# A change to a kernel

A Trainium2 kernel in raw Bass. Each change is traced through the code before it is run; then its result is given, and at the end why.

## The inputs

From the reference program:

~~~python
D_MODEL = 1024
BATCH = 1
SEQ = 1024
DEPTH = 1
N_BRANCHES = 4
BRANCH_WIDTH = D_MODEL // 4
RMS_EPS = 1e-6
CONV_WIDTH = 4
GLA_HEADS = 4
GLA_DV = BRANCH_WIDTH // GLA_HEADS
GLA_DK = GLA_DV // 2
GLA_RANK = 16
GLA_GATE_NORM = 16.0
GLA_CHUNK = 64
GLA_QK_W = GLA_HEADS * GLA_DK
GLA_V_W = GLA_HEADS * GLA_DV
LRU_WIDTH = BRANCH_WIDTH
LRU_BLOCKS = 4
LRU_C = 8.0
DIFF_HEADS = 4
DIFF_DV = BRANCH_WIDTH // DIFF_HEADS
DIFF_DH = DIFF_DV // 2
DIFF_QK_W = DIFF_HEADS * 2 * DIFF_DH
DIFF_V_W = DIFF_HEADS * DIFF_DV
Q_BLOCK = 128
GDN_HEADS = 4
GDN_DK = BRANCH_WIDTH // GDN_HEADS
GDN_DV = BRANCH_WIDTH // GDN_HEADS
GDN_CHUNK = 64
GDN_QK_W = GDN_HEADS * GDN_DK
GDN_V_W = GDN_HEADS * GDN_DV
IN_SPLITS = (GLA_QK_W, GLA_QK_W, GLA_V_W, GLA_V_W, 2 * GLA_RANK,
             LRU_WIDTH, LRU_WIDTH,
             DIFF_QK_W, DIFF_QK_W, DIFF_V_W,
             2 * GDN_QK_W + GDN_V_W, GDN_V_W, 4 * GDN_HEADS)
D_IN = sum(IN_SPLITS)
MEM_LEN = 256
XATTN_HEADS = 4
TOP_K = 2
~~~

The reference program's inputs, by name, type and shape:

~~~text
x: float32 [1, 1024, 1024]
mem: float32 [1, 256, 1024]
mix_norm: float32 [1, 1024]
w_in: float32 [1, 1024, 3120]
gla_lr_up: float32 [1, 2, 16, 128]
gla_lr_bias: float32 [1, 2, 128]
gla_norm: float32 [1, 64]
lru_conv_w: float32 [1, 4, 256]
lru_conv_b: float32 [1, 256]
lru_w_a: float32 [1, 2, 4, 64, 64]
lru_b_a: float32 [1, 2, 256]
lru_w_x: float32 [1, 2, 4, 64, 64]
lru_b_x: float32 [1, 2, 256]
lru_lambda: float32 [1, 2, 256]
diff_lq1: float32 [1, 32]
diff_lk1: float32 [1, 32]
diff_lq2: float32 [1, 32]
diff_lk2: float32 [1, 32]
diff_norm: float32 [1, 64]
gdn_conv_w: float32 [1, 4, 768]
gdn_a_log: float32 [1, 2, 4]
gdn_dt_bias: float32 [1, 2, 4]
gdn_norm: float32 [1, 64]
merge_w: float32 [1, 4, 1024, 1024]
merge_b: float32 [1, 4, 1024]
branch_up: float32 [1, 4, 256, 1024]
mix_out: float32 [1, 1024, 1024]
xattn_norm: float32 [1, 1024]
mem_norm: float32 [1, 1024]
xattn_wq: float32 [1, 1024, 1024]
xattn_wkv: float32 [1, 1024, 2048]
xattn_wo: float32 [1, 1024, 1024]
moe_norm: float32 [1, 1024]
moe_w_group: float32 [1, 1024, 4]
moe_b_group: float32 [1, 4]
moe_w_expert: float32 [1, 1024, 32]
moe_b_expert: float32 [1, 32]
moe_w1: float32 [1, 32, 1024, 512]
moe_w3: float32 [1, 32, 1024, 512]
moe_w2: float32 [1, 32, 512, 1024]
final_norm: float32 [1024]
~~~

## The kernel

This version passes the check below. Parts that the changes do not touch are left out, as marked.

~~~python
import math
from contextlib import ExitStack
import concourse.bass as bass
from concourse import mybir
P = 128
T = 1024
D = 1024
KT = D // P
TT = T // P
NH = 4
WS = 256.0
GSCALE = 1 / 16
NLAND = 4
PSCALE = 16.0
# ... lines 15 to 51 left out
    def mark(self, *key):
        self.n += 1
        assert key not in self.found, (self.name, key)
        self.found[key] = self.n
        return self.sem, 1
    def at(self, *key):
        if self.known is None:
            return self.sem, 1
        return self.sem, self.known[self.name][key]
    def last(self):
        return self.sem, self.n
def plan_panels(A):
# ... lines 64 to 72 left out
    def tm(name):
# ... lines 74 to 112 left out
def plan_schedule(panels):
    order = []
    at = [0]
# ... lines 116 to 144 left out
        for step in between:
# ... lines 146 to 172 left out
        more = u + 1 < NH * TT
# ... lines 174 to 178 left out
    gdn = [("fin", "diff")] + [None] * 10 + [("fin_tr", "diff")] + [None] * 6
    gdn += [("gdn_conv", "nq"), ("gdn_scal",)] + [None] * 5 + [("gdn_silu", "nq")] + [None] * 3 + [("gdn_ss", "nq")] + [None] * 4
# ... lines 181 to 187 stand in the diff
    early = {at: [x for p in ps for x in inv(0, p)] for at, ps in early.items()}
    gdn += [("gdn_a", 0, 0), None]
# ... lines 190 to 199 stand in the diff
            if i in (0, 1) and part in (1, 3, 5):
                gdn += inv(1, 3 * i + part // 2)
            if part == 2 and i and i + 1 < TT:
                gdn += [("gdn_back", 1)] * (i == 2) + [("gdn_load", i + 1)]
    dense("nq", "nk", "nv", *merge(2), between=gdn)
    dense("nz", between=[("fin", "gdn")])
    order.extend([("fin_gate", "gdn"), ("fin_tr", "gdn")])
# ... lines 207 to 214 left out
    last = 2 * NH - 1
# ... lines 216 to 233 left out
def build(nc, A, out, known):
# ... lines 235 to 245 left out
    with ExitStack() as ctx:
        def sem(name):
            return ctx.enter_context(nc.semaphore(name))
        def counter(name):
            if name not in counters:
                counters[name] = Counter(sem(name), name, known)
            return counters[name]
        SB = ctx.enter_context(nc.sbuf_tensor("arena", [P, 52992], F32))
        PS = ctx.enter_context(nc.psum_tensor("psum", [P, 8, 512], F32))
        def f32(off, *shape):
            n = 1
            for s in shape:
                n *= s
            v = SB[:, off:off + n]
            if len(shape) == 2:
                v = v.rearrange("p (a b) -> p a b", b=shape[1])
            if len(shape) == 3:
                v = v.rearrange("p (a b c) -> p a b c", b=shape[1], c=shape[2])
            return v
        def f16(off, *shape):
            n = 1
            for s in shape:
                n *= s
            v = SB[:, off:off + n // 2].bitcast(F16)
            if len(shape) == 2:
                v = v.rearrange("p (a b) -> p a b", b=shape[1])
            if len(shape) == 3:
                v = v.rearrange("p (a b c) -> p a b c", b=shape[1], c=shape[2])
            return v
        at = [0]
        def take(n):
            at[0] += n
# ... lines 278 to 284 stand in the diff
        small = take(3840 - at[0])
        H = (f16(take(4096), KT, T), f16(take(4096), KT, T))
        H_OFF = at[0] - 8192
        MG_OFF = take(8192)
        merged = f32(MG_OFF, KT, T)
        YP_OFF = take(4096)
        Y = [(f16(YP_OFF + 2048 * s, 2, T), f16(YP_OFF + 2048 * s + 1024, 2, T)) for s in range(2)]
        LAND = [f32(take(512), 2, 256) for _ in range(NLAND)]
        W = [(f16(take(1280), 10, 256), f16(take(1280), 10, 256)) for _ in range(2)]
# ... lines 294 to 296 left out
        BR = take(0)
# ... lines 298 to 363 left out
        NQ = f32(BR, 2, T)
        NK = f32(BR + 2048, 2, T)
        NKT = f32(BR + 4096, TT, 256)
# ... lines 367 to 373 stand in the diff
        NLT = [[f32(o + 1024 * d, NH, P) for d in range(2)] for o in LQ_OFF]
        NQT = [[f32(o + 1024 * d + 512, NH, P) for d in range(2)] for o in LQ_OFF]
        NX, NY, NZ_ = ([f32(UN + 2048 + 1536 * d + 512 * j, NH, P) for d in range(2)] for j in range(3))
        NKE, NKD, NWK, NQD, NVN = ([f32(UN + 5120 + 1280 * d + 256 * j, 2, P) for d in range(2)] for j in range(5))
# ... lines 378 to 390 left out
        n_beta = scol(64)
        n_la = scol(64)
        n_t = [scol(64) for _ in range(4)]
        n_eg = scol(192)
        n_cd = scol(32)
        n_al = scol(8)
        n_tmp = scol(240)
        BETA = n_beta.rearrange("p (d c h) -> p d c h", d=2, c=TT)
        LAd = n_la.rearrange("p (d c h) -> p d c h", d=2, c=TT)
        EG = n_eg.rearrange("p (k d c h) -> p k d c h", k=3, d=2, c=TT)
        CD = n_cd.rearrange("p (d c t) -> p d c t", d=2, c=TT)
        FIN = {
            "gla": dict(o=GO, gate=GOGT, tmp=GTMP, row=R_GLAN, scale=1.0, times=1.0, y=1),
            "diff": dict(o=DO, gate=None, tmp=DTMP, row=R_DIFFN, scale=0.8 / PSCALE, times=PSCALE, y=0),
            "gdn": dict(o=NO, gate=NZT, tmp=NTMP, row=R_GDNN, scale=1.0, times=1.0, y=1),
# ... lines 406 to 423 left out
        SLOT = f32(o + 480, 2, TT)
# ... lines 425 to 453 left out
        def bc(ap, *shape):
            return ap.broadcast_to(list(shape))
        def heads(ap):
            return bc(ap.unsqueeze(2), P, NH, 64)
        def over(ap, n=NH):
            return bc(ap.unsqueeze(1), P, n, P)
# ... lines 460 to 565 left out
        def _(pe):
            for step in schedule:
                what = step[0]
                if what == "mm":
# ... lines 570 to 573 left out
                    bank = PS[:, n % 2, :]
# ... lines 575 to 586 left out
                    of = len(items) if kind[0] == "up" else len(items) // 4
# ... lines 588 to 653 left out
                elif what == "gla_s":
# ... lines 655 to 657 left out
                    cs = slice(c * P, c * P + P)
# ... lines 659 to 674 left out
                elif what == "gla_o":
# ... lines 676 to 678 left out
                    cs = slice(c * P, c * P + P)
                    bank = PS[:, 4 + i % 2, 0:256]
# ... lines 681 to 700 left out
                elif what == "diff_qk":
                    u = step[1]
                    h, qt = divmod(u, TT)
# ... lines 704 to 728 left out
                elif what == "diff_pv":
                    u = step[1]
                    h, qt = divmod(u, TT)
# ... lines 732 to 749 left out
                elif what == "gdn_tm":
# ... lines 751 to 753 left out
                    if s != "nq":
                        pe.wait_ge(*(v.at("norm", "nk") if s == "nk" else a.at("silu", "nv")))
                        for j in range(4):
                            pe.wait_ge(*(a.at("ln", "nk", j) if s == "nk" else a.at("tm", "nk", j)))
# ... lines 758 to 762 left out
                            tr.then_inc(*q.mark("tm", s, j))
# ... lines 764 to 771 left out
                elif what == "gdn_a":
# ... lines 773 to 775 left out
                    for d in range(2):
                        c = i if d == 0 else TT - 1 - i
                        cs = slice(c * P, c * P + P)
                        B0, B1, B2 = (PS[:, 2 + 3 * d + b, :].rearrange("p (h n) -> p h n", h=NH) for b in range(3))
                        if part == 0:
                            if i == 0 and d == 0:
                                pe.wait_ge(*counter("act_gdnp").at("tm", "nv", 3))
                                pe.wait_ge(*counter("act_gdnp").at("eg"))
                            pe.wait_ge(*po.at("tla", i, d))
                            if i:
                                pe.wait_ge(*a.at("dt", i - 1, d))
# ... lines 787 to 804 stand in the diff
                            for h in range(NH):
                                tr = nc.tensor.transpose(B1[:, h, :], NLT[s][0][:, h, :], ident)
                            tr.then_inc(*q.mark("l0", i))
                elif what == "gdn_c":
                    i, part = step[1:]
                    s = i % 2
                    q, v, a, po = (counter(f"{e}_gdn") for e in ("pe", "vec", "act", "pool"))
                    for d in range(2):
                        c = i if d == 0 else TT - 1 - i
                        B0, B1, B2 = (PS[:, 2 + 3 * d + b, :].rearrange("p (h n) -> p h n", h=NH) for b in range(3))
                        if part == 0:
# ... lines 816 to 818 left out
                            else:
                                pe.wait_ge(*v.at("qt", TT - 1, d))
                                pe.wait_ge(*a.at("diag", TT - 1, 0, 3))
                            pe.wait_ge(*po.at("lab", i, d))
                            for t in range(2):
                                mm = nc.tensor.matmul(B1[:, t, :], NWK[d][:, t, :], inc_b if d else inc_f, start=True, stop=True)
                            mm.then_inc(*q.mark("gbc", i, d))
                        if part in (0, 2):
                            if part == 0:
                                pe.wait_ge(*po.at("z", i, d))
# ... lines 829 to 839 stand in the diff
                                    mm = nc.tensor.matmul(B1[:, h, :], NZ_[d][:, h, :], NY[d][:, h, :], start=True, stop=True)
                                mm.then_inc(*q.mark("xy", i, d, lv))
# ... lines 842 to 851 stand in the diff
                                                      NKE[d][:, h // 2, (h % 2) * 64:(h % 2) * 64 + 64], NZ_[d][:, h, :],
                                                      start=True, stop=True)
                            mm.then_inc(*q.mark("wk", i, d))
                        elif part == 5:
                            for h in range(NH):
                                nc.tensor.matmul(PS[:, 3 + 3 * d, h * 64:h * 64 + 64], NZ_[d][:, h, :],
                                                 NVT[:, c, h * 64:h * 64 + 64], start=h == 0, stop=False)
                            pe.wait_ge(*a.at("wk", i, d))
                            if i:
                                pe.wait_ge(*v.at("state", i - 1, d))
                            else:
# ... lines 863 to 867 left out
                        elif part == 6:
# ... lines 869 to 873 left out
                            pe.wait_ge(*v.at("qd", i, d))
                            for t in range(2):
                                nc.tensor.matmul(PS[:, 2 + 3 * d, t * P:t * P + P], NQD[d][:, t, :], NS[d][:, t, :],
                                                 start=t == 0, stop=False)
                            for h in range(NH):
                                mm = nc.tensor.matmul(PS[:, 2 + 3 * d, h * 64:h * 64 + 64], NQT[s][d][:, h, :],
                                                      NVN[d].rearrange("p t n -> p (t n)")[:, h * 64:h * 64 + 64],
                                                      start=False, stop=h == NH - 1)
                            mm.then_inc(*q.mark("o", i, d))
                elif what == "xattn_s":
                    g = step[1]
# ... lines 885 to 999 left out
        def _(sp):
            for step in schedule:
# ... lines 1002 to 1019 left out
                elif step[0] == "diff_stack":
# ... lines 1021 to 1027 left out
                    for m in range(2):
                        rows_of = slice(64 * (h % 2) + 32 * m, 64 * (h % 2) + 32 * m + 32)
                        for j in range(4):
                            to = slice(32 * j, 32 * j + 32)
# ... lines 1032 to 1079 left out
        def _(act):
            S = nc.scalar
            for step in schedule:
# ... lines 1083 to 1092 left out
                elif what == "evac":
# ... lines 1094 to 1097 left out
                    bank = PS[:, n % 2, :]
# ... lines 1099 to 1302 left out
                elif what == "fin_tr":
# ... lines 1304 to 1308 left out
                    for ft in range(2):
                        act.wait_ge(*counter("pe_fin").at("tr", br, ft))
                        S.activation(Y[slot][0][:, ft, :], PS[:, 2 + 2 * ft:4 + 2 * ft, :].rearrange("p a b -> p (a b)"),
                                     ACT.Copy).then_inc(*a.mark("yhi", br, ft))
# ... lines 1313 to 1328 left out
                elif what == "diff_tr":
# ... lines 1330 to 1334 left out
                    S.activation(DAT[u % 2][0][:, 4 * r:4 * r + 4, :], PS[:, 6 + r, :].rearrange("p (k n) -> p k n", k=4), ACT.Copy,
                                 scale=PSCALE).then_inc(*a.mark("at", u, r))
                elif what == "diff_pv":
                    u = step[1]
                    h, qt = divmod(u, TT)
# ... lines 1340 to 1354 left out
                elif what == "gdn_ss":
                    s = step[1]
                    a, v, q = counter("act_gdnp"), counter("vec_gdnp"), counter("pe_gdn")
                    if s != "nv":
# ... lines 1359 to 1365 left out
                        S.activation(NSQ, NSQ, ACT.Exp, scale=-0.5, bias=lneighth if s == "nq" else 0.0).then_inc(*a.mark("rn", s))
                elif what == "gdn_tm":
                    s = step[1]
                    a, v, q = counter("act_gdnp"), counter("vec_gdnp"), counter("pe_gdn")
                    if s != "nq":
                        for j in range(4):
                            act.wait_ge(*q.at("tm", s, j))
                            S.activation((NKT if s == "nk" else NVT)[:, 2 * j:2 * j + 2, :],
                                         PS[:, 2 + j, :].rearrange("p (c n) -> p c n", c=2), ACT.Copy).then_inc(*a.mark("tm", s, j))
                elif what == "gdn_scal":
# ... lines 1376 to 1378 left out
                    for d in range(2):
                        S.activation(BETA[:, d], ba[:, 0, d], ACT.Sigmoid).then_inc(*a.mark("beta", d))
                    act.wait_ge(*v.at("nabs"))
                    S.activation(n_t[1], n_t[1], ACT.Exp).then_inc(*a.mark("e"))
                    S.activation(n_al, rows[:, R_ALOG:R_ALOG + 8], ACT.Exp).then_inc(*a.mark("al"))
                elif what == "gdn_gam":
                    a, v = counter("act_gdnp"), counter("vec_gdnp")
                    act.wait_ge(*counter("pe_gdn").at("gam"))
                    S.activation(n_eg, PS[:, 6, 0:192], ACT.Exp).then_inc(*a.mark("eg"))
                elif what == "gdn_a":
# ... lines 1389 to 1397 left out
                    elif part == 2:
                        for d in range(2):
                            act.wait_ge(*(v.at("lt", i, 1) if d else q.at("l0", i)))
                            for b in range(4):
                                bp = slice(32 * b, 32 * b + 32)
                                src = NLT[i % 2][1][bp] if d else PS[bp, 3, :].rearrange("p (h n) -> p h n", h=NH)
                                S.activation(GDIAG[i // 4][bp, 8 * (i % 4) + 4 * d:8 * (i % 4) + 4 * d + 4, :], src[:, :, bp], ACT.Copy)                                    .then_inc(*a.mark("diag", i, d, b))
                elif what == "gdn_c":
                    i, part = step[1:]
                    a, v, q = (counter(f"{e}_gdn") for e in ("act", "vec", "pe"))
                    for d in range(2):
                        c = i if d == 0 else TT - 1 - i
                        if part == 0:
                            act.wait_ge(*q.at("gbc", i, d))
                            if i < 2:
# ... lines 1413 to 1418 stand in the diff
                                .then_inc(*a.mark("wk", i, d))
                        elif part == 6 and i < 4:
                            act.wait_ge(*q.at("o", i, d))
                            S.activation(NO[:, c, :], PS[:, 2 + 3 * d, 0:256], ACT.Copy).then_inc(*a.mark("o", i, d))
                elif what == "gdn_out":
                    i = step[1]
                    act.wait_ge(*counter("vec_gdn").at("qt", i, 1))
                    S.dma_start(A["gdn_lq"][i], LQ[i % 2]).then_inc(lq_out[i % 2], 16)
                elif what == "gdn_ship":
                    b = step[1]
                    act.wait_ge(*counter("act_gdn").at("diag", 4 * b + 3, 1, 3))
                    S.dma_start(A["gdn_diag"][b].rearrange("u (p c) -> p u c", c=32), GDIAG[b]).then_inc(diag_out[b], 16)
                elif what == "gdn_read":
                    b = step[1]
                    act.wait_ge(diag_out[b], 16)
                    if b:
                        act.wait_ge(*counter("pe_gdn").at("qk", TT - 1, 1))
                    S.dma_start(NU[b].rearrange("p r c -> p (r c)"), A["gdn_diag"][b].rearrange("u (b f) -> (u b) f", b=4)).then_inc(diag_in[b], 16)
                elif what == "gdn_back":
                    b = step[1]
                    act.wait_ge(*counter("vec_gdn").at("inv", b))
                    for n, m in enumerate((NU[b], NUT[b])):
                        S.dma_start(A["gdn_inv"][b, n].rearrange("u (b f) -> (u b) f", b=4), m.rearrange("p r c -> p (r c)")).then_inc(inv_out[b], 16)
                elif what == "gdn_load":
                    i = step[1]
                    s = i % 2
                    q = counter("pe_gdn")
                    act.wait_ge(lq_out[s], 16 * TT // 2)
# ... lines 1447 to 1454 stand in the diff
                    for n in range(2):
                        S.dma_start(XZC[s][:, 8 * n:8 * n + 8, :],
                                    A["gdn_inv"][i // 4, n, 8 * (i % 4):8 * (i % 4) + 8].rearrange("u (p c) -> p u c", c=32)).then_inc(lq_in[s], 16)
                elif what == "x_again":
                    act.wait_ge(*counter("pe_fin").at("tr", "gdn", 1))
# ... lines 1460 to 1462 left out
                elif what == "merged_pair":
                    a = counter("act_pair")
                    for k in [step[1]]:
                        act.wait_ge(*counter("pool_merge").at(g_of["up", 3, k, 1]))
                        S.activation(MP[0][:, k, :], merged[:, k, :], ACT.Copy, scale=0.5 / WS).then_inc(*a.mark("merged", k))
# ... lines 1468 to 1471 left out
                elif what == "xattn_s":
                    g = step[1]
                    a, v, q = (counter(f"{e}_xattn") for e in ("act", "vec", "pe"))
                    for j in range(4):
# ... lines 1476 to 1478 left out
                        S.activation(XP[g % 2][:, j, :], PS[:, 2 + j // 2, (j % 2) * 256:(j % 2) * 256 + 256], ACT.Exp,
                                     scale=1 / 16, bias=x_mx[g % 2][:, j:j + 1], accum_out=x_l[g % 2][:, j:j + 1])\
                            .then_inc(*a.mark("p", g, j))
                elif what == "xattn_t":
                    g = step[1]
                    a, v, q = (counter(f"{e}_xattn") for e in ("act", "vec", "pe"))
                    for m in range(2):
# ... lines 1486 to 1488 left out
                        S.activation(XPT[g % 2][0][:, m, :], PS[:, 4 + m, :], ACT.Copy).then_inc(*a.mark("pt", g, m))
# ... lines 1490 to 1505 left out
            def silu(e):
                act.wait_ge(pe_a1, e + 1)
                after(act, vec_g, e)
                S.activation(SL, PS[:, 2, :], ACT.Silu, scale=1 / WS).then_inc(act_sl, 1)
            def x_copy(e, s):
                for half in range(2):
                    act.wait_ge(pe_xt, 2 * e + 1 + half)
                    S.activation(XT[s][0][:, 4 * half:4 * half + 4, :], PS[:, half, :].rearrange("p (k n) -> p k n", k=4),
                                 ACT.Copy).then_inc(act_xt, 1)
            def y_copy(e, s, n):
                after(act, y_out[s], 16 * n)
                for half in range(2):
                    act.wait_ge(pe_y, 2 * e + 1 + half)
                    S.activation(YB[s][:, half, :], PS[:, 5 + half, :], ACT.Copy, scale=1 / (WS * GSCALE)).then_inc(act_y, 1)
                act.wait_ge(act_y, 2 * e + 2)
                S.dma_start(YROWS[bass.ds(e * P, P), :], YB[s].rearrange("p a b -> p (a b)")).then_inc(y_out[s], 16)
            def g_copy(e):
                act.wait_ge(pe_gt, e + 1)
                S.activation(GUT[0], PS[:, 4, :].rearrange("p (k n) -> p k n", k=KE), ACT.Copy).then_inc(act_gt, 1)
# ... lines 1525 to 1560 left out
        def _(dve):
# ... lines 1562 to 1581 left out
            for step in schedule:
# ... lines 1583 to 1591 left out
                elif what == "evac":
# ... lines 1593 to 1596 left out
                    bank = PS[:, n % 2, :]
# ... lines 1598 to 1731 left out
                elif what == "gla_scan":
# ... lines 1733 to 1738 left out
                    for c in range(TT):
                        cs = slice(c * P, c * P + P)
# ... lines 1741 to 1753 left out
                elif what == "gla_mul":
# ... lines 1755 to 1761 left out
                    V.scalar_tensor_tensor(QT_, GQK[:, 0, :], 32 ** -0.5, TB, ALU.mult, ALU.mult).then_inc(*v.mark("qt", d))
                    for h in range(NH):
                        hp = slice(32 * h, 32 * h + 32)
# ... lines 1765 to 1811 left out
                        V.scalar_tensor_tensor(o3, o3, f["scale"], bc(gain.unsqueeze(1), P, 32, 64), ALU.mult, ALU.mult)\
# ... lines 1813 to 1843 left out
                elif what == "diff_qk":
                    u = step[1]
                    h, qt = divmod(u, TT)
# ... lines 1847 to 1908 left out
                elif what == "gdn_scal":
# ... lines 1910 to 1915 left out
                    for d in range(2):
                        V.tensor_tensor(t3[0][:, d], ba[:, 1, d], bc(dtb[:, d].unsqueeze(1), P, TT, NH), ALU.add).then_inc(*v.mark("a", d))
                    dve.wait_ge(*v.last())
                    V.tensor_scalar(n_t[2], n_t[0], -1.0, None, ALU.mult).then_inc(*v.mark("neg"))
                    dve.wait_ge(*v.last())
                    V.tensor_tensor(n_t[1], n_t[0], n_t[2], ALU.min).then_inc(*v.mark("nabs"))
                    dve.wait_ge(*a.at("e"))
                    log1p(n_t[1], n_t[2], n_t[3], n_la, v, "log1p")
                    V.scalar_tensor_tensor(n_t[0], n_t[0], 0.0, n_la, ALU.max, ALU.add).then_inc(*v.mark("sp"))
                    dve.wait_ge(*v.last())
                    dve.wait_ge(*a.at("al"))
                    for d in range(2):
                        V.scalar_tensor_tensor(LAd[:, d], t3[0][:, d], -1.0, bc(al[:, d].unsqueeze(1), P, TT, NH), ALU.mult, ALU.mult)\
                            .then_inc(*v.mark(*(("la",) if d else ("la0",))))
                elif what == "gdn_gam":
                    v, a = counter("vec_gdnp"), counter("act_gdnp")
                    dve.wait_ge(*a.at("eg"))
                    for par in range(2):
                        hp = slice(64 * par, 64 * par + 64)
                        V.tensor_copy(n_cd[hp, :].rearrange("p (a t) -> p a t", t=2),
                                      n_eg[hp, 128:192].rearrange("p (a t u) -> p a t u", t=2, u=2)[:, :, :, par])\
                            .then_inc(*v.mark("cd", par))
                elif what == "gdn_a":
# ... lines 1939 to 1941 left out
                    for d in range(2):
                        c = i if d == 0 else TT - 1 - i
                        B1, B2 = (PS[:, 3 + 3 * d + b, :].rearrange("p (h n) -> p h n", h=NH) for b in range(2))
                        if part == 1:
                            dve.wait_ge(*po.at("dts", i, d))
                            if i >= 2:
                                dve.wait_ge(*(a.at("diag", i - 2, 1, 3) if d else q.at("l0", i - 2)))
                            V.tensor_tensor(NLT[s][d], NQT[s][d], bc(BETA[:, d, c, :].unsqueeze(2), P, NH, P), ALU.mult)\
                                .then_inc(*v.mark("dt1", i, d))
                            dve.wait_ge(*v.last())
                            dve.wait_ge(*q.at("kk", i, d))
                            V.tensor_tensor(NLT[s][d], B1[:, :, :], NLT[s][d], ALU.mult).then_inc(*v.mark("lt", i, d))
                            dve.wait_ge(*q.at("qk", i, d))
                            V.tensor_tensor(NQT[s][d], B2[:, :, :], NQT[s][d], ALU.mult).then_inc(*v.mark("qt", i, d))
                elif what == "gdn_inv":
                    b, first_row, next_row = step[1:]
                    v = counter("vec_gdn")
                    U, UT = NU[b], NUT[b]
                    if first_row == 1:
                        dve.wait_ge(diag_in[b], 16)
                    for j in range(first_row, next_row):
                        n = 31 - j
                        part = n_tmp[:, 0:n * j].rearrange("p (r c) -> p r c", c=j)
                        V.tensor_tensor(part, bc(U[:, j + 1:32, j:j + 1], P, n, j), bc(U[:, j:j + 1, 0:j], P, n, j), ALU.mult)\
                            .then_inc(*v.mark("term", b, j))
                        dve.wait_ge(*v.last())
                        V.tensor_tensor(U[:, j + 1:32, 0:j], U[:, j + 1:32, 0:j], part, ALU.subtract).then_inc(*v.mark("row", b, j))
                        dve.wait_ge(*v.last())
                    if next_row == 31:
# ... lines 1971 to 1974 left out
                        for m in (U, UT):
                            V.memset(m.rearrange("p r c -> p (r c)")[:, ::33], 1.0).then_inc(*v.mark(*(("inv", b) if m is UT else ("one", b))))
                elif what == "gdn_c":
                    i, part = step[1:]
                    v, a, q, po = (counter(f"{e}_gdn") for e in ("vec", "act", "pe", "pool"))
# ... lines 1980 to 1995 stand in the diff
                        elif part == 5:
                            dve.wait_ge(*q.at("v", i, d))
                            V.tensor_tensor(NVN[d].rearrange("p t (u n) -> p (t u) n", u=2),
                                            PS[:, 3 + 3 * d, 0:256].rearrange("p (h n) -> p h n", h=NH), heads(BETA[:, d, c, :]),
                                            ALU.mult).then_inc(*v.mark("vn", i, d))
                        elif part == 6:
                            dve.wait_ge(*q.at("u", i, d))
                            V.tensor_tensor(NKE[d], PS[:, 4 + 3 * d, 0:256].rearrange("p (t n) -> p t n", t=2), over(bd64, 2), ALU.mult)\
# ... lines 2004 to 2030 left out
                elif what == "xattn_n":
                    g = step[1]
                    v, a, q = (counter(f"{e}_xattn") for e in ("vec", "act", "pe"))
                    for j in range(2):
# ... lines 2035 to 2037 left out
                        V.tensor_tensor(XP[g % 2][:, 2 * j:2 * j + 2, :], XP[g % 2][:, 2 * j:2 * j + 2, :],
                                        bc(x_l[g % 2][:, 2 * j:2 * j + 2].unsqueeze(2), P, 2, 256), ALU.mult).then_inc(*v.mark("pn", g, j))
# ... lines 2040 to 2066 left out
                then(V.tensor_tensor(dst, w, bc(r_wm.unsqueeze(2), P, TT, n), ALU.is_equal), key, "one")
# ... lines 2068 to 2091 left out
            then(V.tensor_tensor(r_a, r_o1, r_o2, ALU.add), "both")
# ... lines 2093 to 2110 left out
            then(V.scalar_tensor_tensor(r_pos, bc(K_E.unsqueeze(1), P, TT, NE), float(P), r_pos, ALU.mult, ALU.add), "slots")
# ... lines 2112 to 2114 left out
            slots = SLOT.rearrange("p k t -> p (k t)")
# ... lines 2116 to 2133 left out
            then(V.tensor_tensor(r_gs, r_gs, r_gm, ALU.mult), "sums")
# ... lines 2135 to 2199 left out
        def _(pool):
# ... lines 2201 to 2219 left out
            G.memset(nmask, 0.0).then_inc(*c.mark("nm0"))
# ... lines 2221 to 2230 left out
            pool.wait_ge(*c.last())
            for b in range(4):
# ... lines 2233 to 2241 stand in the diff
                    select(part, part, [[-2 * B, n], [0, B]], 0 if d else -B, 1, ALU.is_ge, 0.0, ("nm", d, lv, 1))
                    pool.wait_ge(*c.last())
                    select(part, part, [[2 * B, n], [0, B]], B - 1 if d else 2 * B - 1, -1, ALU.is_ge, 0.0, ("nm", d, lv, 2))
            for step in schedule:
                what = step[0]
                if what == "evac":
# ... lines 2248 to 2250 left out
                    if kind[0] == "up" and kind[1] != 1:
                        dst = merged[:, kind[2], kind[3] * 512:kind[3] * 512 + 512]
                        pool.wait_ge(*counter("vec_evac").at(n))
                        G.tensor_tensor(dst, dst, SG[2 + (gate_no[n] - 1) % 2], ALU.add).then_inc(*counter("pool_merge").mark(n))
                elif what == "lru_dir":
                    d, t = step[1:]
                    po = counter("pool_lru")
                    if d + t == 0:
                        pool.wait_ge(*c.at("zero_row"))
                        G.dma_start(YROWS[NE * P:, :].rearrange("(b p) d -> p b d", p=P),
                                    bc(ZERO_ROW.unsqueeze(1), P, NOV, D)).then_inc(spare_rows, 16)
# ... lines 2262 to 2279 left out
                elif what == "mm" and kind_of[gid[step[1], step[2]]] == ("nq", 0, 0) and step[3] == 0:
                    po = counter("pool_gdnp")
                    pool.wait_ge(*counter("pe_diff").at("tr", NH * TT - 1, 1))
                    pool.wait_ge(*counter("vec_diff").at("max", NH * TT - 1, 1))
                    G.memset(RAW[0][:, :, 0:2], 0.0).then_inc(*po.mark("pad0"))
# ... lines 2285 to 2311 stand in the diff
                    po, v, q, a = (counter(f"{e}_gdn") for e in ("pool", "vec", "pe", "act"))
                    if part == 0:
                        for d in range(2):
                            c_ = i if d == 0 else TT - 1 - i
                            if i == 0 and d == 0:
                                pool.wait_ge(*counter("vec_gdnp").at("cd", 1))
                                pool.wait_ge(*counter("act_gdnp").at("tm", "nv", 3))
                            if i:
                                pool.wait_ge(*q.at("seg", i - 1, d))
                            G.tensor_tensor(NX[d], over(inc_b if d else inc_f), bc(LAd[:, d, c_, :].unsqueeze(2), P, NH, P), ALU.mult)\
                                .then_inc(*po.mark("tla", i, d))
                    elif part == 1:
                        for d in range(2):
                            pool.wait_ge(*a.at("dt", i, d))
                            after(pool, lq_out[s], 16 * (i // 2))
                            G.tensor_tensor(NQT[s][d], NY[d], over(inc_b if d else inc_f), ALU.mult).then_inc(*po.mark("dts", i, d))
                elif what == "gdn_c":
# ... lines 2329 to 2331 left out
                    def spread(dst, of, d):
# ... lines 2333 to 2335 left out
                    if part == 0:
                        for d in range(2):
# ... lines 2338 to 2340 left out
                            spread(NX[d], d, d).then_inc(*po.mark("x", i, d))
                            spread(NZ_[d], 1 - d, d).then_inc(*po.mark("z", i, d))
                            if i == 0:
                                pool.wait_ge(diag_out[1], 16)
                            c_ = i if d == 0 else TT - 1 - i
                            G.tensor_copy(NWK[d].rearrange("p t (u n) -> p (t u) n", u=2), heads(LAd[:, d, c_, :]))\
                                .then_inc(*po.mark("lab", i, d))
                    elif part == 1:
                        for d in range(2):
                            c_ = i if d == 0 else TT - 1 - i
# ... lines 2351 to 2357 left out
                elif what == "norm_stats" and step[1] == "x2":
                    po = counter("pool_route")
                    pool.wait_ge(*counter("pool_merge").at(g_of["up", 3, KT - 1, 1]))
# ... lines 2361 to 2439 left out
~~~

## The check

Each version is built for the chip and then run in the instruction-level simulator with its race detector on. The run must end, and the outputs must be finite and agree with the reference within bounds. A version can fail by a data race, a semaphore race, a deadlock, NaN or inf, wrong values, a read of memory that it has not written, or a refusal by the build. The simulator fills memory that was never written with NaN and refuses most reads of bytes that still belong to an earlier tile. The race detector takes semaphore waits and drains, with what follows from them, as order. Queue order serves between TensorE's matmuls and transposes, except in the row-tile case below; on another engine it does not order a compute instruction's write after an earlier compute instruction's read, whatever the distance. It also counts as data races, when nothing orders them, two engines on one PSUM bank and 32-partition quadrant, reads included; two matmuls from different row tiles of one tiling mode into one bank and quadrant; and two Pool instructions in which different Q7 cores both read or both write the same 16 partitions, the cores being counted from each operand's start partition. A wait on an engine's compute instruction covers its earlier compute instructions. Most reads of SBUF or PSUM bytes last written under another tensor's name are refused, padding included.

## Change 1, to the kernel above

~~~diff
--- before.py
+++ after.py
@@ -181,7 +181,7 @@
     gdn += [("gdn_norm", "nq"), ("gdn_gam",)] + [None] * 4
     gdn += [("gdn_conv", "nk")] + [None] * 5 + [("gdn_silu", "nk")] + [None] * 3 + [("gdn_ss", "nk")] + [None] * 4
     gdn += [("gdn_norm", "nk")] + [None] * 2 + [("gdn_tm", "nk")] + [None] * 2
-    gdn += [("gdn_conv", "nv")] + [None] * 5 + [("gdn_silu", "nv")] + [None] * 3 + [("gdn_tm", "nv"), ("gdn_kb", 0)]
+    gdn += [("gdn_conv", "nv")] + [None] * 5 + [("gdn_silu", "nv")] + [None] * 3 + [("gdn_tm", "nv")]
     steps_of = ([(j, min(j + 3, 31)) for j in range(1, 31, 3)], [(j, j + 5) for j in range(1, 31, 5)])
     inv = lambda b, p: [("gdn_inv", b, *steps_of[b][p])]
     early = {(4, 1): (0,), (4, 2): (1, 2), (5, 0): (3,), (5, 1): (4,), (5, 2): (5,), (6, 0): (6,), (6, 1): (7,), (6, 2): (8, 9)}
@@ -190,10 +190,10 @@
     for i in range(TT):
         gdn += [("gdn_a", i, 1)] + early.get((i, 0), []) + [None]
         if i + 1 < TT:
-            gdn += [("gdn_a", i + 1, 0), ("gdn_kb", i + 1)]
-        gdn += early.get((i, 1), []) + [("gdn_a", i, 2), None] + early.get((i, 2), [])
+            gdn += [("gdn_a", i + 1, 0)]
+        gdn += early.get((i, 1), []) + [("gdn_a", i, 2)] + [("gdn_load", 0)] * (i == 7) + [None] + early.get((i, 2), [])
         gdn += [("gdn_out", i)] + [("gdn_ship", 0)] * (i == 3) + [("gdn_back", 0)] * (i == 6) + [None] + [("gdn_read", 0)] * (i == 3)
-    gdn += [("gdn_ship", 1), ("gdn_load", 0), ("gdn_load", 1), None, ("gdn_read", 1), None]
+    gdn += [("gdn_ship", 1), ("gdn_load", 1), ("gdn_read", 1)]
     for i in range(TT):
         for part in range(7):
             gdn += [("gdn_c", i, part)] + [None] * (1, 1, 1, 1, 1, 1, 0)[part]
@@ -278,7 +278,7 @@
             return at[0] - n
         ident, inc_f, inc_b, st_f, st_b, ones, bd64 = (f32(take(P), P) for _ in range(7))
         gla_bd = f32(take(256), 256)
-        nmask = f16(take(2 * P), 4, P)
+        nmask = f16(take(P), 2, P)
         blk_of = f32(take(4), 4)
         cols = f32(take(NCOLS), NCOLS)
         rows = f32(take(NROWS), NROWS)
@@ -367,7 +367,7 @@
         NVT = f32(BR + 6144, TT, 256)
         NO = f32(BR + 8192, TT, 256)
         NS = [f32(BR + 10240 + 256 * d, 2, P) for d in range(2)]
-        NKB = [f32(BR + 10752 + 512 * d, NH, P) for d in range(2)]
+        OFF = ((slice(64, P), slice(0, 64)), (slice(0, 64), slice(64, P)))
         UN = BR + 11776
         LQ_OFF = (UN, YP_OFF + 2048)
         LQ = [f32(o, 2048) for o in LQ_OFF]
@@ -787,18 +787,19 @@
                             nc.tensor.matmul(B0[:, :, :], st_f if d else st_b, NX[d], start=True, stop=True)\
                                 .then_inc(*q.mark("seg", i, d))
                         elif part == 1:
-                            pe.wait_ge(*po.at("kb", i, d, 1, 1))
                             if i:
                                 pe.wait_ge(*v.at("lt", i - 1, d))
                                 if d == 0:
                                     pe.wait_ge(*a.at("diag", i - 1, 0, 3))
                             for h in range(NH):
-                                mm = nc.tensor.matmul(B1[:, h, :], NKB[d][:, h, :], NK[:, h // 2, cs], start=True, stop=True)
+                                hp = slice(64 * (h % 2), 64 * (h % 2) + 64)
+                                mm = nc.tensor.matmul(B1[:, h, :], NK[hp, h // 2, cs], NK[hp, h // 2, cs], start=True, stop=True)
                             mm.then_inc(*q.mark("kk", i, d))
                             if i:
                                 pe.wait_ge(*v.at("qt", i - 1, d))
                             for h in range(NH):
-                                mm = nc.tensor.matmul(B2[:, h, :], NKB[d][:, h, :], NQ[:, h // 2, cs], start=True, stop=True)
+                                hp = slice(64 * (h % 2), 64 * (h % 2) + 64)
+                                mm = nc.tensor.matmul(B2[:, h, :], NK[hp, h // 2, cs], NQ[hp, h // 2, cs], start=True, stop=True)
                             mm.then_inc(*q.mark("qk", i, d))
                         elif d == 0:
                             pe.wait_ge(*v.at("lt", i, 0))
@@ -829,11 +830,13 @@
                             else:
                                 pe.wait_ge(*v.at("z", i, d, 5))
                             for h in range(NH):
-                                mm = nc.tensor.matmul(B0[:, h, :], NLT[s][d][:, h, :], NX[d][:, h, :], start=True, stop=True)
+                                rows_y, cols_y = (slice(None), slice(None)) if part == 0 else OFF[d]
+                                mm = nc.tensor.matmul(B0[rows_y, h, cols_y], NLT[s][d][cols_y, h, rows_y], NX[d][cols_y, h, cols_y],
+                                                      start=True, stop=True)
                             mm.then_inc(*q.mark("y", i, d, 5 + part // 2))
                         elif part in (1, 3):
                             lv = 5 + part // 2
-                            pe.wait_ge(*v.at("yn", i, d, lv))
+                            pe.wait_ge(*(v if lv == 5 else a).at("yn", i, d, lv))
                             if lv == 5:
                                 pe.wait_ge(*a.at("qd", i, d))
                                 for h in range(NH):
@@ -842,10 +845,12 @@
                                 if i:
                                     pe.wait_ge(*v.at("um", i - 1, d))
                             for h in range(NH):
-                                mm = nc.tensor.matmul(B2[:, h, :], NY[d][:, h, :], NZ_[d][:, h, :], start=True, stop=True)
+                                rows_y, cols_y = (slice(None), slice(None)) if lv == 5 else OFF[d]
+                                mm = nc.tensor.matmul(B2[cols_y, h, rows_y], NY[d][rows_y, h, cols_y], NZ_[d][rows_y, h, rows_y],
+                                                      start=True, stop=True)
                             mm.then_inc(*q.mark("zy", i, d, lv))
                         elif part == 4:
-                            pe.wait_ge(*v.at("z", i, d, 6))
+                            pe.wait_ge(*a.at("z", i, d, 6))
                             pe.wait_ge(*po.at("kd", i, d))
                             for h in range(NH):
                                 mm = nc.tensor.matmul(PS[64 * (h % 2):64 * (h % 2) + 64, 2 + 3 * d, (h // 2) * P:(h // 2) * P + P],
@@ -1413,6 +1418,16 @@
                                 act.wait_ge(diag_out[1], 16)
                             S.activation(NQD[d], PS[:, 3 + 3 * d, 0:256].rearrange("p (t n) -> p t n", t=2), ACT.Exp)\
                                 .then_inc(*a.mark("qd", i, d))
+                        elif part in (2, 3):
+                            rows_y, cols_y = OFF[d]
+                            if part == 2:
+                                act.wait_ge(*q.at("y", i, d, 6))
+                                S.activation(NY[d][rows_y, :, cols_y], PS[rows_y, 2 + 3 * d, :].rearrange("p (h n) -> p h n", h=NH)[:, :, cols_y],
+                                             ACT.Copy, scale=-1.0).then_inc(*a.mark("yn", i, d, 6))
+                            else:
+                                act.wait_ge(*q.at("zy", i, d, 6))
+                                S.activation(NZ_[d][cols_y, :, rows_y], PS[cols_y, 4 + 3 * d, :].rearrange("p (h n) -> p h n", h=NH)[:, :, rows_y],
+                                             ACT.Copy).then_inc(*a.mark("z", i, d, 6))
                         elif part == 4:
                             act.wait_ge(*q.at("wk", i, d))
                             S.activation(NWK[d], PS[:, 2 + 3 * d, 0:256].rearrange("p (t n) -> p t n", t=2), ACT.Copy, scale=-1.0)\
@@ -1447,8 +1462,7 @@
                     act.wait_ge(inv_out[i // 4], 32)
                     if i < 2:
                         act.wait_ge(*q.at("l0", TT - 2 + i))
-                        act.wait_ge(*q.at("qk", TT - 1, 1))
-                        act.wait_ge(*counter("act_gdn").at("diag", TT - 1, 1, 3))
+                        act.wait_ge(*counter("act_gdn").at("diag", TT - 2 + i, 1, 3))
                     else:
                         act.wait_ge(*q.at("o", i - 2, 1))
                     S.dma_start(LQ[s], A["gdn_lq"][i]).then_inc(lq_in[s], 16)
@@ -1980,16 +1994,13 @@
                     for d in range(2):
                         c = i if d == 0 else TT - 1 - i
                         B0, B1, B2 = (PS[:, 2 + 3 * d + b, :].rearrange("p (h n) -> p h n", h=NH) for b in range(3))
-                        if part in (0, 2):
-                            lv = 5 + part // 2
-                            dve.wait_ge(*q.at("y", i, d, lv))
-                            V.tensor_tensor(NY[d], B0[:, :, :], over(nmask[:, 2 * d + lv - 5, :]), ALU.mult).then_inc(*v.mark("yn", i, d, lv))
-                        elif part in (1, 3):
-                            lv = 5 + part // 2
-                            dve.wait_ge(*q.at("zy", i, d, lv))
-                            if lv == 5:
-                                V.tensor_tensor(NX[d], B1[:, :, :], NX[d], ALU.add).then_inc(*v.mark("x", i, d, lv))
-                            V.tensor_tensor(NZ_[d], B2[:, :, :], NZ_[d], ALU.add).then_inc(*v.mark("z", i, d, lv))
+                        if part == 0:
+                            dve.wait_ge(*q.at("y", i, d, 5))
+                            V.tensor_tensor(NY[d], B0[:, :, :], over(nmask[:, d, :]), ALU.mult).then_inc(*v.mark("yn", i, d, 5))
+                        elif part == 1:
+                            dve.wait_ge(*q.at("zy", i, d, 5))
+                            V.tensor_tensor(NX[d], B1[:, :, :], NX[d], ALU.add).then_inc(*v.mark("x", i, d, 5))
+                            V.tensor_tensor(NZ_[d], B2[:, :, :], NZ_[d], ALU.add).then_inc(*v.mark("z", i, d, 5))
                         elif part == 4:
                             dve.wait_ge(*a.at("qd", i, d))
                             V.tensor_tensor(NQD[d], NQD[d], NQ[:, :, c * P:c * P + P], ALU.mult).then_inc(*v.mark("qd", i, d))
@@ -2233,9 +2244,9 @@
                 G.memset(blk_of[32 * b:32 * b + 32, b:b + 1], 1.0).then_inc(*c.mark("blk", b))
                 pool.wait_ge(*c.last())
             for d in range(2):
-                for lv in (5, 6):
+                for lv in (5,):
                     B = 2 ** lv
-                    part = nmask[:, 2 * d + lv - 5, :].rearrange("p (n s b) -> p n s b", s=2, b=B)[:, :, d, :]
+                    part = nmask[:, d, :].rearrange("p (n s b) -> p n s b", s=2, b=B)[:, :, d, :]
                     G.memset(part, -1.0).then_inc(*c.mark("nm", d, lv, 0))
                     pool.wait_ge(*c.last())
                     n = P // (2 * B)
@@ -2285,27 +2296,7 @@
                     G.memset(RAW[0][:, :, 2 + T:4 + T], 0.0).then_inc(*po.mark("pad"))
                     for d in range(2):
                         G.memset(NS[d], 0.0).then_inc(*po.mark(*(("s0",) if d else ("s00",))))
-                        G.memset(NKB[d], 0.0).then_inc(*po.mark("kb0", d))
                     pool.wait_ge(*po.last())
-                elif what == "gdn_kb":
-                    i = step[1]
-                    po, q = counter("pool_gdn"), counter("pe_gdn")
-                    for d in range(2):
-                        c_ = i if d == 0 else TT - 1 - i
-                        cs = slice(c_ * P, c_ * P + P)
-                        if i == 0:
-                            pool.wait_ge(*counter("act_gdnp").at("tm", "nv", 3))
-                        else:
-                            pool.wait_ge(*q.at("qk", i - 1, d))
-                        for t in range(2):
-                            for u in range(2):
-                                if po.n:
-                                    pool.wait_ge(*po.last())
-                                if counter("pool_merge").n:
-                                    pool.wait_ge(*counter("pool_merge").last())
-                                hp = slice(64 * u, 64 * u + 64)
-                                G.tensor_copy(NKB[d][hp, 2 * t + u, :], NK[hp, t, cs]).then_inc(*po.mark("kb", i, d, t, u))
-                                pool.wait_ge(*po.last())
                 elif what == "gdn_a":
                     i, part = step[1:]
                     s = i % 2
~~~

### Trace

1. The hunks, in order.
- Schedule: every `gdn_kb` step goes; `("gdn_load", 0)` moves to just after `("gdn_a", 7, 2)`.
- `nmask` shrinks to `[P, 2, P]`; `NKB` is replaced by the slice table `OFF`.
- PE `gdn_a` part 1: the `kb` wait goes; the `kk` (B1) and `qk` (B2) matmuls take `NK[hp]`, `NQ[hp]` with K=64.
- PE `gdn_c` parts 2 and 3: quarter-block matmuls through `OFF[d]`; the `yn` and `z` waits of level 6 move to counter `act_gdn`.
- ACT `gdn_c` parts 2 and 3: new copies from PSUM into `NY`, `NZ_`.
- ACT `gdn_load`: the `qk` wait goes; the `diag` wait becomes `TT - 2 + i`.
- DVE `gdn_c`: level 6 removed; `nmask[:, d, :]`.
- Pool: mask of level 5 only; the `NKB` memset and the `gdn_kb` block removed.

2. The new `gdn_a` part 1 matmuls, run for i=0, d=0. `B0, B1, B2 = PS[:, 2 + 3 * d + b, :]`, so B1 is bank 3 and B2 is bank 4; for d=1 they are banks 6 and 7. The line is `nc.tensor.matmul(B1[:, h, :], NK[hp, h // 2, cs], NK[hp, h // 2, cs], start=True, stop=True)` with `hp = slice(64 * (h % 2), 64 * (h % 2) + 64)`.
- h=0: operands on SBUF partitions 0-63, output bank 3, columns 0-127.
- h=1: operands on partitions 64-127, bank 3, columns 128-255.
- h=2: partitions 0-63, columns 256-383.
- h=3: partitions 64-127, columns 384-511.
The stationary operand is 64 by 128, so M=128 and every output covers all four quadrants of the bank.

3. Are these different row tiles? The Trainium skill, "TensorE: Matmul & The Clock Gate", states that the row position of a tile follows the partition at which the operands start in SBUF, and that matmuls in distinct row groups run concurrently. So h=0 and h=2 sit at row 0, h=1 and h=3 at row 64, all with the same shape of 64 rows by 128 columns. The old operands `NKB[d][:, h, :]` and `NK[:, h // 2, cs]` spanned 128 partitions, a single full tile.

4. Does anything separate h=0 from h=1? The loop body holds the slice and the matmul only; `mm.then_inc(*q.mark("kk", i, d))` stands after the loop, on h=3. No `wait_ge` and no drain lies between the four. The check withholds queue order across row tiles, and counts two matmuls from different row tiles of one mode into one bank and quadrant as a race. The Trainium skill, "PSUM — Partial Sum Buffer", says the same of the chip: different row tiles may not use one bank at the same time, software must synchronise them, and disjoint columns of the bank still collide. The pair h=0, h=1 into bank 3 is therefore a bank conflict, first at `("gdn_a", 0, 1)`. The `qk` loop repeats it in bank 4, d=1 in banks 6 and 7, and so does each trip up to i=7, on any timing.

5. Waits lost with `gdn_kb`. PE waited on `kb`, which followed `("tm", "nv", 3)`. PE part 0 at i=0, d=0 still has `pe.wait_ge(*counter("act_gdnp").at("tm", "nv", 3))`, and `gdn_tm` has PE wait on `v.at("norm", "nk")`, so the reads of `NK` follow the norm; `norm nq` is scheduled earlier on the same engine. The `qk` wait protected `NKB` only. The Pool self-waits also went: `pool.wait_ge(*po.last())` and the `pool_merge` wait. The `tla` product reads `over(inc_f)`, `LAd` and writes `NX[d]`, all from partition 0, as does the merge add, so each core keeps its own 16 partitions and no cross-core pair arises there. The removed copies with `hp` starting at 64 were what needed those waits.

6. `gdn_c` part 2. For d=0, `OFF[0]` gives rows_y=64:128, cols_y=0:64. Operands `NLT[s][0][0:64, h, 64:128]` and `NX[0][0:64, h, 0:64]` are both at row 0; output `B0[64:128, h, 0:64]` in bank 2. All four heads share one row tile. For d=1 the operands sit at 64:128 and the output goes to bank 5, partitions 0-63: another row tile, but another bank. Part 3 mirrors this into bank 4 (d=0, operands at 64:128) and bank 7 (d=1, operands at 0:64). One row tile per bank, so no conflict of the kind in step 4.

7. The new ACT copies. Part 2 waits `q.at("y", i, d, 6)`, reads `PS[rows_y, 2 + 3 * d]` columns cols_y, which that matmul wrote, and writes `NY[d][rows_y, :, cols_y]` on the same partitions. The wait covers the earlier PE reads of `NY` in part 1; the DVE write of `NY` precedes them through `v.at("yn", i, d, 5)`. Part 3 waits `zy` level 6, which covers PE's read of `NZ_[d][rows_y, h, rows_y]`; the write goes to `[cols_y, :, rows_y]`. DVE's read of bank 4 at level 5 is ordered by `pe.wait_ge(*v.at("z", i, d, 5))` in part 2. Part 4 waits `a.at("z", i, d, 6)`, covering ACT's read of bank 2 before `wk` overwrites it. ScalarE may read PSUM and write SBUF.

8. Values at level 6. The copy replaces an add, which holds if that block of `NZ_` is zero after level 5. `spread` is left out, so this is not settled from the printed lines. The scale -1.0 matches `G.memset(part, -1.0)` of the old mask. `nmask` is written for d=0,1 at index d and read at index d; the shape agrees.

9. The moved `("gdn_load", 0)`. It writes `LQ[0]`, the slot of i=6. It waits `lq_out[0]` at 16*8//2=64, met by `gdn_out` for i=0,2,4,6, all scheduled earlier; `inv_out[0]` at 32 from `gdn_back` 0 after i=6, two DMAs; `l0` of 6; `diag` of (6,1,3). The last readers of slot 0 are thus covered. It also writes `XZC[0]`, whose definition is left out; whether dropping the `qk` wait matters for it cannot be read here. `gdn_load` 1 needs `lq_out[1]` at 64, after `gdn_out` 7, which precedes it. No cycle appears among these waits.

10. Weighing. Space only shrinks, the operand shapes start at partitions 0 or 64 and look buildable, and steps 5 to 7 close. Steps 8 and 9 leave points open on unprinted lines, but both come later in the schedule than `("gdn_a", 0, 1)`. The conflict of step 4 is certain on every schedule and comes first: heads 0 and 1 write bank 3 from row tiles 0 and 64 with no semaphore between them. The forecast is a data race of the PSUM bank kind.

Verdict before the run: it fails with a data race (chance of passing: 5 in 100).

### Result

The version failed with a data race.

~~~text
PsumBankConflict: PSUM bank conflict (core 0): PE WRITE(psum) and the earlier PE WRITE(psum) both use PSUM bank 3, partitions 0-31, and nothing orders them: the earlier instruction is PE instruction #4041 and engine PE is only synchronized with PE instructions through #4032. PSUM collision: two Tensor Engine matmuls from different row tiles (stationary operands at SBUF partitions 0 and 64, tiling mode 64x128) write the same PSUM bank quadrant (partitions 0-127 and 0-127) without ordering. The PE array runs different row tiles of one tiling mode concurrently; on trn2 this is NRT error 1004 (PSUM_COLLISION) at 4 or more fp32 columns per matmul and silently wrong sums at 1-2 columns.
Prior Instruction I-4668 :  PE Matmult out=[dt.float32@psum_set+1536:[[4096, 128], [1, 128]]] in=[dt.float32@arena_set+35584:[[52992, 64], [1, 128]], dt.float32@arena_set+35584:[[52992, 64], [1, 128]]] start_tensor_calc=True stop_tensor_calc=True tile_size=(64, 128) tile_position=(0, 0) 
Current Instruction I-4669 :  PE Matmult out=[dt.float32@psum_set+1664:[[4096, 128], [1, 128]]] in=[dt.float32@arena_set+3427072:[[52992, 64], [1, 128]], dt.float32@arena_set+3427072:[[52992, 64], [1, 128]]] start_tensor_calc=True stop_tensor_calc=True tile_size=(64, 128) tile_position=(64, 0) 
~~~

## Trying a fix

Step 4 of the trace found this fault. I-4668 and I-4669 are heads 0 and 1 of `kk` for i=0, d=0: row tiles 0 and 64, offsets 1536 and 1664, bank 3. The `qk` loop repeats the slip. Each loop needs one completed-matmul wait between its two row tiles.

~~~diff
--- before.py
+++ after.py
@@ -792,12 +792,18 @@
                                 if d == 0:
                                     pe.wait_ge(*a.at("diag", i - 1, 0, 3))
-                            for h in range(NH):
+                            for h in (0, 2, 1, 3):
                                 hp = slice(64 * (h % 2), 64 * (h % 2) + 64)
+                                if h == 1:
+                                    mm.then_inc(*q.mark("kk_even", i, d))
+                                    pe.wait_ge(*q.last())
                                 mm = nc.tensor.matmul(B1[:, h, :], NK[hp, h // 2, cs], NK[hp, h // 2, cs], start=True, stop=True)
                             mm.then_inc(*q.mark("kk", i, d))
                             if i:
                                 pe.wait_ge(*v.at("qt", i - 1, d))
-                            for h in range(NH):
+                            for h in (0, 2, 1, 3):
                                 hp = slice(64 * (h % 2), 64 * (h % 2) + 64)
+                                if h == 1:
+                                    mm.then_inc(*q.mark("qk_even", i, d))
+                                    pe.wait_ge(*q.last())
                                 mm = nc.tensor.matmul(B2[:, h, :], NK[hp, h // 2, cs], NQ[hp, h // 2, cs], start=True, stop=True)
                             mm.then_inc(*q.mark("qk", i, d))
~~~

Heads 0 and 2 share a row tile; the wait on head 2 covers both before heads 1 and 3 start. Head 3 still carries `kk` or `qk`, and the `lt` and `qt` waits order successive trips. The new marks raise the counter in PE order and depend only on earlier matmuls, so no deadlock appears. The remaining risk is a hidden second fault: `XZC[0]` under the moved load, or a nonzero block in `NZ_`, both resting on unprinted lines. Chance of passing: 84 in 100.

The patched version passed the check.

The run confirms the repair of both loops and shows no second fault hidden behind it; neither loop's repair was tested alone, and the patched version was not run on a chip. The patch cures the fault and keeps the change, but gives up overlap between the row tiles. The cause's "needs one completed-matmul wait" is too strong: a separate bank for each row tile would also do. The printed lines show no further place to mend.

## Why change 1 failed

The rule that decides comes from the message and from the Trainium skill, "PSUM — Partial Sum Buffer": matmuls from different row tiles of one tiling mode must not write one bank and quadrant unordered, even at disjoint columns. Before the change, the zero-padded `NKB[d][:, h, :]` spanned 128 partitions, one tile, so queue order sufficed.

A chip would be harmed: 128 fp32 columns exceed the 4 at which error 1004 was measured (not run for this kernel).

The trace in hindsight. Step 4 decided it, on steps 2 and 3, and it also named the repeat in the `qk` loop, which the patched version mends as well.

Three steps rested on left-out lines: step 5 (the engine of `norm nq`, the layout of `SG`), step 8 (`spread`) and step 9 (`XZC`). The patched version keeps the level-6 copies, the early `("gdn_load", 0)` and the Pool stream as the change left them, and it passed, so the check found no fault there. The lines themselves remain unread.

To carry over. When a change cuts a matmul's operands from 128 partitions to slices starting at 0 and 64, list the row tile and the PSUM bank of each matmul in the loop. Two row tiles of one tiling mode must not write one bank and quadrant without a semaphore wait or drain between them, whatever their columns; separate banks or quadrants, or operands that share one row tile, also do.
